# Fourier and bidirectional state-space mixer with a gated feed-forward block

A Trainium2 kernel in Tile, and a series of changes to it. Each change is traced through the code, then its result is given.

The kernel projects normalised rows to Fourier, gate, token and state columns, using weights split into high and low parts, and then walks sixteen chunks of 128 rows from the last to the first. For each chunk `state_terms` writes the forward and backward state products to `ch.off` and `ch.offb`, `skip_terms` adds the skip product, and `weights` turns the decay tiles `ch.ab` into masked score weights. `outputs_mm` gathers these in the PSUM pair `ch.yT`; gating, norms, the output projection and the residual follow. `chunk_step` interleaves work of the current, next and two previous chunks, much of it as Python generators whose advances issue a few instructions each, so the order of its calls is the issue order of the ordered engines. Tile adds the semaphores and hands each tile a slot of its tag at the first write, which the tile keeps until its last access.

## The inputs

The reference program's inputs, by name, type and shape:

~~~text
x: float32 [1, 2048, 1024]
c: float32 [1, 1024]
ctx: float32 [1, 256, 1024]
c_ctx: float32 [1024]
w_ada: float32 [1, 1024, 6144]
b_ada: float32 [1, 6144]
g_pre_mix: float32 [1, 1024]
g_post_mix: float32 [1, 1024]
g_pre_ffn: float32 [1, 1024]
g_post_ffn: float32 [1, 1024]
w_in: float32 [1, 1024, 2840]
conv_w: float32 [1, 1792, 7]
conv_b: float32 [1, 1792]
dt_bias: float32 [1, 2, 12]
a_log: float32 [1, 2, 12]
d_skip: float32 [1, 12]
g_ssd: float32 [1, 768]
w_out: float32 [1, 1024, 1024]
w_gate: float32 [1, 1024, 2816]
w_up: float32 [1, 1024, 2816]
w_down: float32 [1, 2816, 1024]
~~~

## The kernel

This version passes the check below. Parts that the changes do not touch are left out, as marked.

~~~python
import heapq
import math
from contextlib import ExitStack
from types import SimpleNamespace
import numpy as np
import concourse.bass as bass
import concourse.tile as tile
from concourse import mybir
from concourse._compat import with_exitstack
F32 = mybir.dt.float32
F32R = mybir.dt.float32r
BF16 = mybir.dt.bfloat16
I32 = mybir.dt.int32
AF = mybir.ActivationFunctionType
ALU = mybir.AluOpType
PSUM = bass.MemoryType.PSUM
DRAM = bass.MemoryType.DRAM
P = 128
D = 1024
KD = D // P
SEQ = 2048
CTX = 256
NCH = SEQ // P
HALF = 1024
ROW = 64
UF0, Z0, X0, B0, C0, DT0 = 0, 256, 1024, 1792, 2304, 2816
XB, BB, CB, ZB = 6, 4, 4, 6
NH = 12
HD = 64
NG = 4
HPG = 3
GW = HPG * HD
DFF = 2816
NF = DFF // P
EPS = 1e-6
# ... lines 36 to 59 left out
class Pace:
    def __init__(self):
        self.now, self.t, self.busy, self.heap, self.count = 0.0, 0.0, {}, [], 0
        self.window, self.hurry, self.issued, self.forced = False, False, 0, 0
# ... lines 64 to 72 left out
    def start(self, gen, delay=0.0):
        chain = SimpleNamespace(gen=gen, done=False, t=self.now + delay)
        self.push(chain)
        return chain
    def push(self, chain):
        self.count += 1
        heapq.heappush(self.heap, (chain.t, self.count, chain))
    def step(self, chain):
        self.t = chain.t
        wait = next(chain.gen, self)
        chain.done = wait is self
        chain.t = self.t + (0.0 if chain.done else wait or 0.0)
        self.t = self.now
    def due(self):
        while self.heap and self.heap[0][0] <= self.now:
            chain = heapq.heappop(self.heap)[2]
            if not chain.done:
                self.step(chain)
                if not chain.done:
                    self.push(chain)
    def drain(self, *chains):
        self.forced += 1
        for chain in chains:
            while not chain.done:
                issued = self.issued
                self.step(chain)
                if self.issued == issued and not chain.done and self.heap:
                    other = heapq.heappop(self.heap)[2]
                    if not other.done:
                        if other is not chain:
                            self.step(other)
                        if not other.done:
                            self.push(other)
        self.forced -= 1
class Paced:
    def __init__(self, engine, name, pace):
        self.engine, self.name, self.pace, self.table = engine, name, pace, None
# ... lines 110 to 131 left out
def fourier_ssd_block(ctx, tc, a):
    nc = tc.nc
    pace = Pace()
    V, S, G, T = (Paced(e, n, pace) for e, n in
# ... lines 136 to 147 left out
    cp = ctx.enter_context(tc.tile_pool(name="cp", bufs=1))
    sm = ctx.enter_context(tc.tile_pool(name="sm", bufs=1))
    dp = ctx.enter_context(tc.tile_pool(name="dp", bufs=1, space=DRAM))
    pms = ExitStack()
    pm = pms.enter_context(tc.tile_pool(name="pm", bufs=2, space=PSUM))
    ap = ctx.enter_context(tc.tile_pool(name="ap", bufs=2))
    wp = ctx.enter_context(tc.tile_pool(name="wp", bufs=2))
    gs = ExitStack()
    cq = gs.enter_context(tc.tile_pool(name="cq", bufs=1))
    g_ = gs.enter_context(tc.tile_pool(name="g", bufs=2))
    pxs = ExitStack()
    px = pxs.enter_context(tc.tile_pool(name="px", bufs=2, space=PSUM))
    def mm():
        return pm.tile([P, 2, 512], F32, tag="mm", name="mm")
    def pair():
        return px.tile([P, 2, 512], F32, tag="y", name="y", bufs=1)
    def bank():
        return px.tile([P, 512], F32, tag="a", name="a")
    def act(slot, dt=F32R, shape=(P, KD, 512)):
        return ap.tile(list(shape), dt, tag=slot, name="act" + slot)
    def scratch(name, shape):
        return dp.tile(shape, F32, tag=name, name=name)
    def wload(src, shape):
        raw = wp.tile(shape, F32, tag="raw", name="raw", bufs=4)
        dma(raw, src)
        return raw
    def wparts(raw, shape, engine=V, first=None, pool=wp, tags=("hi", "lo")):
        hi = pool.tile(shape, F32R, tag=tags[0], name="hi")
        (first.tensor_copy if first else S.copy)(hi, raw)
        lo = pool.tile(shape, F32R, tag=tags[1], name="lo")
        engine.tensor_tensor(lo, raw, hi.bitcast(F32), op=ALU.subtract)
        return hi, lo
    def wsplit(src, shape):
        return wparts(wload(src, shape), shape)
    def rsqrt_steps(ssq, n, scale, out):
        ms = sm.tile([P, n], F32, tag="rq_ms", name="rq_ms", bufs=4)
        V.tensor_scalar(ms, ssq, scale, EPS, ALU.mult, ALU.add)
        yield
        y = sm.tile([P, n], F32, tag="rq_y", name="rq_y", bufs=7)
        G.tensor_tensor(y, ms, mhalf[:, 0:n], op=ALU.pow)
        out.append(y)
        yield
    def rsqrt_cols(ssq, n, scale):
        out = []
        for _ in rsqrt_steps(ssq, n, scale, out):
            pass
        return out[0]
    def steps(gen, n=99):
        for _ in range(n):
            if next(gen, 0) == 0:
                return
    idle = iter(())
    ident = cp.tile([P, P], F32, name="ident")
    put(ident, a["k_c"][:, 0:P])
    kc = cq.tile([P, 2 * P + 24 + 256], F32, name="kc")
# ... lines 203 to 205 left out
    ones = cp.tile([P, P], F32, name="ones")
    V.memset(ones, 1.0)
    mhalf = cp.tile([P, 4], F32, name="mhalf")
    V.memset(mhalf, -0.5)
    def load_rows(pool, src, tags=("xt",) * 4):
        xt = []
        for t, rows in enumerate(src):
            xx = pool.tile([P, D], F32, tag=tags[t], name="xt", bufs=4 if tags[t] == "xt" else 2)
            dma(xx, rows)
            xt.append(xx)
        return xt
    def norm_steps(pool, xt, junk="v"):
        n = len(xt)
        ssq = pool.tile([P, 4], F32, tag="ssq", name="ssq")
        for t in range(n):
            jk = pool.tile([P, D], BF16, tag=junk, name="junk")
# ... lines 222 to 229 left out
    def modulate_steps(pool, xt, hi, lo, scol, shcol, psum, tags=("v",), share=False, ks=range(KD)):
        n = len(xt)
        w = n * P
        for k in ks:
# ... lines 234 to 236 left out
            v = pool.tile([P, 512], F32, tag=tags[k % len(tags)], name="v")
# ... lines 238 to 242 left out
    def section_rows(sec, i=0):
        base = 0 if sec == 2 else sec * HALF + i * 512
        src = ctx_d if sec == 2 else x_d
        return [src[base + t * P : base + (t + 1) * P, :] for t in range(2 if sec == 2 else 4)]
    xt0 = load_rows(g_, section_rows(0, 0)[:2])
    crow = g_.tile([16, P], F32, tag="v", name="crow")
# ... lines 249 to 254 left out
    ccol = cp.tile([P, 16], F32, name="ccol")
    V.tensor_copy(ccol, pt[:, 0:16])
    ccol2 = ccol.rearrange("p (j k) -> p k j", j=2)
    vrow = g_.tile([44, P], F32, tag="v", name="vrow")
# ... lines 259 to 262 left out
    aneg = cp.tile([P, 24], F32, name="aneg")
    put(aneg, a["a_log"].rearrange("l d h -> (l d h)").partition_broadcast(P))
    vcol = cp.tile([P, 44], F32, name="vcol")
    gpre, gssd, convb, bcol = vcol[:, 0:8], vcol[:, 8:14], vcol[:, 14:28], vcol[:, 28:44]
    c32 = g_.tile([P, KD, 32], F32, tag="lh", name="c32", bufs=1)
# ... lines 268 to 270 left out
    def ada_load(half, kb):
        src = w_ada[kb * P : (kb + 1) * P, 0 : 2 * D].rearrange("p (q h c) -> h p q c", q=2, h=2)
        dma(wa[half][kb // 4][:, kb % 4], src[half])
    mcs = cp.tile([P, 2, 16], F32, name="mcs")
# ... lines 275 to 277 left out
    def ada_block(half, kb):
        if kb == 0:
            pa[half] = pair()[:, 0, 0:256]
        for n in range(4):
            w = wa[half][kb // 4][:, kb % 4, n // 2, n % 2 * 256 : (n % 2 + 1) * 256]
            T.matmul(pa[half][32 * n : 32 * n + 32], c32[:, kb, :], w, start=kb == 0, stop=kb == KD - 1)
# ... lines 284 to 296 left out
    def ada_steps():
        for i in range(4):
            acc = g_.tile([P, D], F32, tag="adacc", name="adacc", bufs=1)
            for kb in range(KD):
                wa = wp.tile([P, D], F32, tag="raw", name="adaw", bufs=4)
# ... lines 302 to 312 left out
            br = wp.tile([1, D], F32, tag="raw", name="br", bufs=4)
# ... lines 314 to 320 left out
            if i != 1:
                gr = wp.tile([1, D], F32, tag="raw", name="gr", bufs=4)
# ... lines 323 to 329 left out
    lda = cq.tile([P, NCH, 24], F32, name="lda")
    eacs = cq.tile([P, NCH, 24], F32, name="eacs")
    dtb1 = cq.tile([P, NCH, NH], F32, name="dtb1")
    scs = cq.tile([P, NCH + 2, 24], F32, name="scs")
    hdec = cq.tile([P, NCH + 2, 24], F32, name="hdec")
# ... lines 335 to 343 left out
    def project_step(ps, w, acts, i, k):
        (hi, lo), (xh, xl, n) = w, acts
        for j, (wt, xx) in enumerate(((hi, xh), (hi, xl), (lo, xh))):
            T.matmul(ps[:, i, 0:n], wt[:, k, :], xx[:, k, 0:n], start=k == 0 and j == 0, stop=k == KD - 1 and j == 2)
# ... lines 348 to 361 left out
    def dt_section(acts, sec):
# ... lines 363 to 374 left out
        sb = g_.tile([48, HALF], F32, tag="tok", name="dt_sb")
        S.copy(sb[:, 0 : nch * P], ps[0:48].rearrange("p a b -> p (a b)")[:, 0 : nch * P])
        dtp = g_.tile([P, 6, 192], F32, tag="dtp", name="dtp", bufs=1)
        v, u, z, q, dt, da = (dtp[:, i, 0:n24] for i in range(6))
        yield
        def b24(t):
            return t.unsqueeze(1).to_broadcast([P, nch, 24])
        def v3(t):
            return t.rearrange("p (c h) -> p c h", h=24)
# ... lines 384 to 427 left out
        if sec < 2:
# ... lines 429 to 435 left out
            at = g_.tile([96, 2, P], F32, tag="v", name="dt_at")
# ... lines 437 to 441 left out
    def conv(ps, n, row, j, res):
        long = n == HALF
        u = g_.tile([P, n], F32, tag="u" if long else "l_cT", name="u")
        convs.append(u)
        S.copy(u, ps[:, 0:n])
        acc = g_.tile([P, n], F32, tag="acc" if long else "sc", name="acc")
# ... lines 448 to 464 left out
    def to_tokens(acc, n, dst, j):
        nt = n // P
        st = g_.tile([P, HALF], F32, tag="tok", name="tok")[:, 0:n]
# ... lines 468 to 475 left out
    def column_block(kind, j, sec, ps):
# ... lines 477 to 490 left out
        elif kind == "z":
            sz = g_.tile([P, HALF], F32, tag="tok", name="sz")
# ... lines 493 to 495 left out
        elif kind == "u":
            uf = g_.tile([P, HALF], F32, tag="tok", name="uf")
            S.copy(uf, ps)
            put(ufT_d[sec][j], uf)
    off = {"u": UF0, "z": Z0, "x": X0, "B": B0, "C": C0}
    def hb(t, n=HD):
        return t.unsqueeze(2).to_broadcast([P, t.shape[1], n])
    def heads(t):
        return t.rearrange("p (h e) -> p h e", e=HD)
    def weighted(ci, d, xt):
        xd = g_.tile([P, NH * HD], F32, tag="xd", name="xd", bufs=1)
        G.tensor_tensor(heads(xd), heads(xt), hb(scs[:, ci, d * NH : (d + 1) * NH]), op=ALU.mult)
        return xd
    def chunk_state(ci, d, xd, bt, h_prev, h, ahead=None):
        es = slice(d * NH, (d + 1) * NH)
        if h_prev is not None:
# ... lines 512 to 528 left out
    def new_h():
        return g_.tile([P, NH * HD], F32, tag="h", name="h")
    hstate = {"f": None, "b": None}
    hbfin_d = scratch("hbfin", [P, NH * HD])
    def load_tok(c):
        sec, i = (2, c - NCH) if c >= NCH else divmod(c, 8)
        xt = g_.tile([P, NH * HD], F32, tag="l_x", name="l_x")
        dma(xt, xtok_d[sec][i])
        bt = g_.tile([P, BB * P], F32, tag="l_b", name="l_b")
        dma(bt, btok_d[sec][i])
        return xt, bt
    def scan_steps(sec):
        if sec == 2:
# ... lines 542 to 548 left out
            h = g_.tile([P, NH * HD], F32, tag="dtp", name="hc", bufs=1)
# ... lines 550 to 568 left out
    def spare():
        yield
        while not (pace.hurry or pace.forced) and pace.busy["DVE"] > pace.now + 1.2:
            yield 0.1
# ... lines 573 to 586 left out
    def fourier_steps():
        tt = act("B", F32, (P, 4, 4, 256))
        wk = act("B", F32, (P, 4, 4, 256))
        for fb in range(2):
# ... lines 591 to 619 left out
            for p in range(4):
                kf = g_.tile([P, 4, 2, P], F32, tag="xt", name="kf", bufs=4)
                dma(kf, a["k_f"][:, p])
                gg = g_.tile([P, 4, 256], F32, tag="xt", name="gg", bufs=4)
# ... lines 624 to 633 left out
    def group(kind, sec):
        return [(kind, j, sec) for j in range({"z": ZB, "u": 2, "x": XB, "B": BB, "C": CB}[kind])]
# ... lines 636 to 646 left out
    def modulated(sec, xt, slot, *how):
        s = 1 if sec == 2 else 0
        hi, lo = act(slot), act(slot)
        return (hi, lo, len(xt) * P), modulate_steps(g_, xt, hi, lo, scc[:, s, :], shc[:, s, :], *how)
    wraw, wq = {}, {}
    def want(bi):
        if bi < len(blocks) and blocks[bi][0] != "dt":
            kind, j, sec = blocks[bi]
            c0 = off[kind] + j * P
            wraw[bi] = wload(w_in[:, :, c0 : c0 + P], [P, KD, P])
    def split(bi, *engines, **where):
        if bi in wraw:
            wq[bi] = wparts(wraw.pop(bi), [P, KD, P], *engines, **where)
        yield
    PAIRS = ((3, 2), (1, 0))
    NJ = NF // 2
    GATE_UP = (w_gate, w_up)
    def sequence(p, j):
        if p == 0 and j == 0:
            return [(0, 0), (1, 0), (0, 4), (0, 1), (0, 2), (0, 3), (0, 6), (1, 4), (0, 5), (1, 1), (1, 2), (1, 3), (1, 5), (1, 6)]
        return [(m, i) for m in range(2) for i in range(7)]
# ... lines 668 to 671 left out
    def quad_load(j, m, h):
        if (j, m, h) not in quads and j < 2 * NJ:
            c = 256 * (j % NJ)
            quads[j, m, h] = wload(GATE_UP[m][:, 4 * h : 4 * h + 4, c : c + 256], [P, 4, 256])
    def quad(j, m, r, h):
        quad_load(j, m, h)
        return quads[j, m, h][:, :, r * P : (r + 1) * P]
    def weight_block(j, m, i):
# ... lines 680 to 683 left out
        if i in (1, 3) and key not in sums:
            s1, s2 = (ta[0].tile([P, 4, P], F32, tag="ws", name="ws", bufs=3) for _ in range(2))
# ... lines 686 to 692 left out
        s = ta[0].tile([P, 4, P], F32, tag="ws", name="ws", bufs=3)
# ... lines 694 to 699 left out
    def make(kind, p, j, m, i):
# ... lines 701 to 704 left out
        w = wp.tile([P, 2, 4, P], F32R, tag=("hi", "lo")[pos[1] % 2], name="wa")
# ... lines 706 to 712 left out
    ORDER = ((1, 2, 6, 7, 4, 5, 3), (1, 6, 7, 4, 5, 3, 2))
    PIECE = {1: 0, 2: 1, 4: 2, 5: 3, 6: 4, 7: 5, 3: 6}
    SHARE = (("A", (11, 0), (11, 1)), ("A", (21, 0), (21, 1)), ("q", (11, 2), (22, 2)), ("B", (21, 2), (12, 2)),
# ... lines 716 to 719 left out
    def qslot(shape, dt=F32):
        return ff.p3.tile(list(shape), dt, tag="q", name="slot")
# ... lines 722 to 732 left out
    def hidden_loads(ahead):
        while hpos[0] < min(hpos[1] + ahead + 1, 14 * ((NJ + 1) // 2)):
            pi, f2 = divmod(hpos[0], (NJ + 1) // 2)
            p, i = divmod(pi, 7)
            n = min(2, NJ - 2 * f2)
            raw = wp.tile([P, 2, 512], F32, tag="raw", name="hraw", bufs=4)
            dma(raw[:, 0:n], hgate_d[p][f2][:, 0:n, PIECE[ORDER[p][i]]])
            hraw[pi, f2] = raw
            hpos[0] += 1
    def down_parts(p, i, f):
        hpos[1] = (7 * p + i) * ((NJ + 1) // 2) + f // 2
        hidden_loads(3 if f % 2 == 0 else 2)
        def block(b):
            return wblock[p, (b, f // 4)][:, f % 4]
        def temp():
            return ta[0].tile([P, 512], F32, tag="ws", name="wt", bufs=3)
        def sub(engine, out, x, y):
            engine.tensor_tensor(out, x, y, op=ALU.subtract)
            return out
# ... lines 752 to 764 left out
        w = wp.tile([P, 2, 512], F32R, tag=("hi", "lo")[pos[1] % 2], name="wd")
# ... lines 766 to 769 left out
        h = ta[0].tile([P, 2, 512], F32R, tag=tag, name="hd", bufs=bufs)
# ... lines 771 to 773 left out
    def fetch(n):
        while pos[1] < min(pos[0] + n, len(stream)):
            ready[pos[1]] = make(*stream[pos[1]])
            pos[1] += 1
    def next_w():
        fetch(4)
        pos[0] += 1
        return ready.pop(pos[0] - 1)
    x2_d = [scratch(f"x2{c}", [P, D]) for c in range(NCH)]
    mcol = cp.tile([P, 16], F32, name="mcol")
    wo_hi, wo_lo, hs = [], [], {}
    ordered = {mybir.EngineType.PE, mybir.EngineType.DVE, mybir.EngineType.Activation, mybir.EngineType.Pool}
    def chunk_loads(c, fourier=True):
        ch = SimpleNamespace(c=c)
# ... lines 788 to 790 left out
        ch.hf = g_.tile([P, NH * HD], F32, tag="lh", name="l_h", bufs=1)
        dma(ch.hf, hin_d[c])
        ch.bT = g_.tile([P, BB, P], F32, tag="v", name="l_bT")
        dma(ch.bT, bT_d[s].rearrange("g n q -> n g q")[:, :, cs])
        ch.cT = g_.tile([P, CB, P], F32, tag="l_cT", name="l_cT")
        dma(ch.cT, cT_d[s].rearrange("g n q -> n g q")[:, :, cs])
        off = g_.tile([P, D], F32, tag="u", name="off")
        ch.off = off[:, 0 : NH * HD]
        ch.fch = off[:, NH * HD :].rearrange("p (j q) -> p j q", j=2)
        if fourier:
            fourier_load(ch)
        return ch
    def fourier_load(ch):
        for j in range(2):
            dma(ch.fch[:, j, :], fT_d[j][:, ch.c * P : (ch.c + 1) * P])
    def gate_load(ch):
        s, i = divmod(ch.c, 8)
        src = szT_d[s].rearrange("j f q -> f j q")[:, :, i * P : (i + 1) * P]
        ch.sz = g_.tile([P, ZB, P], F32, tag="tok", name="l_sz")
        if last_sz:
            dma(ch.sz[:, 0 : ZB - 1, :], src[:, 0 : ZB - 1, :])
            S.copy(ch.sz[:, ZB - 1, :], last_sz.pop()[:, i * P : (i + 1) * P])
        else:
            dma(ch.sz, src)
    def decay_loads(ch):
        s, i = divmod(ch.c, 8)
        av = acs_d[s][i * 24 : (i + 1) * 24].rearrange("(d h) q -> d h q", d=2)
        ch.ab = []
        for g in range(NG):
            ab = g_.tile([P, 2, HPG, P], F32, tag="xt", name="ab", bufs=4)
            for d in range(2):
                dma(ab[:, d], av[d, g * HPG : (g + 1) * HPG].partition_broadcast(P))
            ch.ab.append(ab)
    def fourier_split(ch):
        ch.yh = wp.tile([P, KD, P], F32R, tag="hi", name="yh")
        ch.yl = wp.tile([P, KD, P], F32R, tag="lo", name="yl")
        S.copy(ch.yh[:, 0:2, :], ch.fch)
        G.tensor_tensor(ch.yl[:, 0:2, :], ch.fch, ch.yh[:, 0:2, :].bitcast(F32), op=ALU.subtract)
    def state_prep(ch):
        ch.h = hs["b"]
        if ch.c > 0:
            ch.xd = weighted(ch.c, 1, ch.xt)
            hs["b"] = new_h()
            G.tensor_tensor(heads(hs["b"]), heads(ch.h), hb(hdec[:, ch.c, NH:]), op=ALU.mult)
    def scores(ch):
        ps = bank()
        for g in range(NG):
            T.matmul(ps[:, g * P : (g + 1) * P], ch.bT[:, g, :], ch.cT[:, g, :], start=True, stop=True)
        yield
        ch.sc = g_.tile([P, NG, P], F32, tag="sc", name="sc")
        S.copy(ch.sc.rearrange("p g q -> p (g q)"), ps)
        dg = g_.tile([P, NG, P], F32, tag="v", name="dg")
        ch.ds = g_.tile([P, NG], F32, tag="ds", name="ds")
        for g in range(NG):
            V.scalar_tensor_tensor(dg[:, g], ps[:, g * P : (g + 1) * P], 1.0, ident, ALU.mult, ALU.mult,
                                   accum_out=ch.ds[:, g : g + 1])
    def state_terms(ch):
        ch.offb = g_.tile([P, NH * HD], F32, tag="adacc", name="offb", bufs=1)
        def products(out, h, hh):
            for gg in range(2):
                g = 2 * hh + gg
                T.matmul(out[:, gg * GW : (gg + 1) * GW], ch.cT[:, g, :], h[:, g * GW : (g + 1) * GW],
                         start=True, stop=True)
        for hh in range(2):
            ps = bank()
            products(ps, ch.hf, hh)
            V.tensor_tensor(heads(ch.off[:, hh * 2 * GW : (hh + 1) * 2 * GW]), heads(ps[:, 0 : 2 * GW]),
                            hb(eacs[:, ch.c, hh * 6 : hh * 6 + 6]), op=ALU.mult)
            yield
        ps = pair()
        for hh in range(2):
            products(ps[:, hh, :], ch.h, hh)
        V.tensor_tensor(ch.offb.rearrange("p (a h e) -> p a h e", a=2, e=HD),
                        ps[:, :, 0 : 2 * GW].rearrange("p a (h e) -> p a h e", e=HD),
                        eacs[:, ch.c, NH:].rearrange("p (a h) -> p a h", a=2).unsqueeze(3).to_broadcast([P, 2, 6, HD]),
                        op=ALU.mult)
        yield
        if ch.c > 0:
            for hh in range(2):
                ps = bank()
                for gg in range(2):
                    g = 2 * hh + gg
                    T.matmul(ps[:, gg * GW : (gg + 1) * GW], ch.bt[:, g * P : (g + 1) * P],
                             ch.xd[:, g * GW : (g + 1) * GW], start=True, stop=True)
                hv = hs["b"][:, hh * 2 * GW : (hh + 1) * 2 * GW]
                V.tensor_tensor(hv, hv, ps[:, 0 : 2 * GW], op=ALU.add)
                yield
    def skip_terms(ch):
        dq = g_.tile([P, NH], F32, tag="dq", name="dq")
        V.tensor_tensor(dq.rearrange("p (g r) -> p g r", r=HPG), dtb1[:, ch.c, :].rearrange("p (g r) -> p g r", r=HPG),
                        ch.ds.unsqueeze(2).to_broadcast([P, NG, HPG]), op=ALU.mult)
        V.tensor_tensor(dq, dq, dsk, op=ALU.add)
        yield
        xq = g_.tile([P, NH * HD], F32, tag="xd", name="xq", bufs=1)
        G.tensor_tensor(heads(xq), heads(ch.xt), hb(dq), op=ALU.mult)
        yield
        V.tensor_tensor(ch.offb, ch.offb, xq, op=ALU.add)
        yield
    def decay_shift(ch, g):
        for d in range(2):
            for r in range(HPG):
                e = d * NH + g * HPG + r
                S.activation(ch.ab[g][:, d, r, :], ch.ab[g][:, d, r, :], AF.Identity, bias=lda[:, ch.c, e : e + 1])
    def decay_pick(ch, g):
        w = ch.ab[g][:, 1]
        V.copy_predicated(w, tri[0].bitcast(I32).unsqueeze(1).to_broadcast([P, HPG, P]), ch.ab[g][:, 0])
        S.activation(w, w, AF.Exp)
    def decay_scores(ch, g):
        w = ch.ab[g][:, 1]
        V.tensor_tensor(w, w, ch.sc[:, g, :].unsqueeze(1).to_broadcast([P, HPG, P]), op=ALU.mult)
    def weights(ch):
        decay_shift(ch, 0)
        yield
        for g in range(NG):
            if g + 1 < NG:
                decay_shift(ch, g + 1)
            decay_pick(ch, g)
            yield
            if g > 0:
                decay_scores(ch, g - 1)
                yield
        decay_scores(ch, NG - 1)
        yield
    def outputs_mm(ch):
        ch.yT = pair().rearrange("p a b -> p (a b)")
        for o in (ch.off, ch.offb):
            for j in range(XB):
                T.matmul(ch.yT[:, j * P : (j + 1) * P], o[:, j * P : (j + 1) * P], ident,
                         start=o is ch.off and j % 4 == 0, stop=False, is_transpose=True)
        for h in range(NH):
            T.matmul(ch.yT[(h % 2) * HD : (h % 2 + 1) * HD, (h // 2) * P : (h // 2 + 1) * P],
                     ch.xt[:, h * HD : (h + 1) * HD], ch.ab[h // HPG][:, 1, h % HPG, :],
                     start=False, stop=h in (6, 7, NH - 2, NH - 1))
    def gate(ch):
        ch.yg = g_.tile([P, ZB, P], F32, tag="acc", name="yg")
        V.tensor_tensor(ch.yg.rearrange("p j q -> p (j q)"), ch.yT[:, 0 : ZB * P],
                        ch.sz.rearrange("p j q -> p (j q)"), op=ALU.mult)
        S.copy(ch.yh[:, 2:, :], ch.yg)
    def gate_split(ch):
        V.tensor_tensor(ch.yl[:, 2:, :], ch.yg, ch.yh[:, 2:, :].bitcast(F32), op=ALU.subtract)
        ch.sq = ch.off.rearrange("p (j q) -> p j q", j=ZB)
        S.activation(ch.sq, ch.yg, AF.Square)
    def square_sums(ch):
        sq = ch.sq
        V.tensor_tensor(sq[:, 0:3], sq[:, 0:3], sq[:, 3:6], op=ALU.add)
        V.tensor_tensor(sq[:, 0], sq[:, 0], sq[:, 1], op=ALU.add)
        V.tensor_tensor(sq[:, 0], sq[:, 0], sq[:, 2], op=ALU.add)
    def out_mm(ps, ch, ks, n, of=None):
        of = of or ks
        for k in ks:
            for j, (a_, w_) in enumerate(((ch.yh, wo_hi[n]), (ch.yl, wo_hi[n]), (ch.yh, wo_lo[n]))):
                T.matmul(ps[:, n, :], a_[:, k, :], w_[:, k, :], start=k == of[0] and j == 0,
                         stop=k == of[-1] and j == 2)
    def fourier_mm(ch):
        ch.pf = mm()
        for n in range(2):
            out_mm(ch.pf, ch, (0, 1), n)
    def fourier_out(ch):
        if ch.c > 0:
            ch.o = wp.tile([P, D], F32, tag="raw", name="o", bufs=4)
        S.copy(ch.o, ch.pf.rearrange("p a b -> p (a b)"))
    def group_norm(ch):
        ps = bank()
        T.matmul(ps[:, 0:1], ch.sq[:, 0], ones[:, 0:1], start=True, stop=True)
        ch.r1 = []
        return rsqrt_steps(ps[:, 0:1], 1, 1.0 / (NH * HD), ch.r1)
    def mix_out(ch, pool=g_, tag="v"):
        V.scalar_tensor_tensor(ch.o, ch.py.rearrange("p a b -> p (a b)"), ch.r1[0], ch.o, ALU.mult, ALU.add)
        jk = pool.tile([P, D], BF16, tag=tag, name="jk", bufs=2 if pool is g_ else 4)
        sq = sm.tile([P, 1], F32, tag="sq1", name="sq1", bufs=2)
        S.activation(jk, ch.o, AF.Square, accum_out=sq)
        ch.r2 = []
        return rsqrt_steps(sq, 1, 1.0 / D, ch.r2)
    def mix_scale(ch):
        V.scalar_tensor_tensor(ch.o, ch.o, ch.r2[0], hs["gmix"], ALU.mult, ALU.mult)
    def residual_load(ch):
        if ch.c > 1:
            ch.xr = wp.tile([P, D], F32, tag="raw", name="xr", bufs=4) if ch.c > 2 else g_.tile([P, D], F32, tag="acc", name="xr")
        dma(ch.xr, x_d[ch.c * P : (ch.c + 1) * P, :])
    def residual(ch, engine):
        engine.tensor_tensor(ch.xr, ch.xr, ch.o, op=ALU.add)
        dma(x2_d[ch.c], ch.xr)
    def tile_norm(t, pair, xf, pool, tag, bufs):
        r, q = divmod(t, 4)
        xn = pool.tile([P, D], F32, tag=tag, name="xn", bufs=bufs)
        dma(xn, x2_d[4 * pair[r] + 3 - q])
        sq = sm.tile([P, 1], F32, tag="sq2", name="sq2", bufs=2)
        jk = xf[r][:, :, (3 - q) * P : (4 - q) * P]
        yield
        S.activation(jk, xn.rearrange("p (k q) -> p k q", k=KD), AF.Square, accum_out=sq)
        yield
        rs = rsqrt_cols(sq, 1, 1.0 / D)
        yield
        V.tensor_scalar(xn, xn, rs, None, ALU.mult)
        normed[t] = xn
    def tile_modulate(t, xn, xf, psum, n):
        r, q = divmod(t, 4)
        out = xf[r][:, :, (3 - q) * P : (4 - q) * P]
        for kk in range(0, KD, n):
            ps = psum()
            for k in range(n):
                T.transpose(ps[:, k * P : (k + 1) * P], xn[:, (kk + k) * P : (kk + k + 1) * P], ident)
            yield
            for k in range(n):
                S.activation(out[:, kk + k, :], ps[:, k * P : (k + 1) * P], AF.Identity,
                             bias=mcol[:, kk + k : kk + k + 1], scale=mcol[:, 8 + kk + k : 9 + kk + k])
    normed = {}
    def norms():
        for t in sorted(prep):
            steps(prep[t], 1)
    EARLY = 4
    TILE_AT = (13, 12, 10, 9, 7, 6, 4, 3)
    prep = {}
    last_sz = []
    def chunk_front(ch):
        state_prep(ch)
        yield 2.0
        steps(scores(ch))
        yield
        yield from state_terms(ch)
        yield
        yield from skip_terms(ch)
    def chunk_step(c, ch, nx, pv, ppv):
# ... lines 1014 to 1016 left out
        if nx:
            decay_loads(nx)
            gate_load(nx)
        r2 = mix_out(pv) if pv else idle
        w = st = sk = score = idle
        if nx:
            score = scores(nx)
            next(score)
            w, st, sk = weights(nx), state_terms(nx), skip_terms(nx)
        gate(ch)
        steps(score)
        gate_split(ch)
        steps(r2)
# ... lines 1030 to 1032 left out
        fourier_mm(ch)
        steps(wo_rest.pop() if wo_rest else idle)
        fourier_out(ch)
        steps(w, 1)
        steps(st, 2)
        steps(sk, 1)
        norms()
        steps(st, 1)
        steps(w, 1)
        steps(st, 1)
        steps(w, 1)
        steps(st)
        steps(sk, 1)
        square_sums(ch)
        steps(w, 2)
        ch.py = mm()
        out_mm(ch.py, ch, range(2, KD), 0)
        md = idle
        if c + 2 in TILE_AT:
            t = TILE_AT.index(c + 2)
            steps(prep.pop(t))
            md = tile_modulate(t, normed.pop(t), xf, lambda: mm().rearrange("p a b -> p (a b)"), KD)
            next(md)
        out_mm(ch.py, ch, range(2, 2 + EARLY), 1, range(2, KD))
        r1 = group_norm(ch)
        if pv:
            residual_load(pv)
        steps(w, 2)
        steps(sk)
        steps(w)
        norms()
        steps(r1)
        if nx:
            fourier_split(nx)
        steps(md)
        if c in TILE_AT:
            t = TILE_AT.index(c)
            prep[t] = tile_norm(t, PAIRS[0], xf, *((wp, "raw", 4) if t % 2 else (g_, "acc", 2)))
            next(prep[t])
        out_mm(ch.py, ch, range(2 + EARLY, KD), 1, range(2, KD))
    def last_step(ch, pv, ppv):
        outputs_mm(ch)
        gate(ch)
        gate_split(ch)
        r2 = mix_out(pv)
        square_sums(ch)
        mix_scale(ppv)
# ... lines 1080 to 1083 left out
        out_mm(ch.py, ch, range(2, KD), 0)
        r1 = group_norm(ch)
        feed_forward(ch, pv)
        steps(r1)
        steps(r2)
        out_mm(ch.py, ch, range(2, KD), 1)
    def wo_load(n, kp):
        raw = wp.tile([P, 2, 512], F32, tag="raw", name="wo", bufs=4)
        dma(raw, w_out[2 * kp * P : 2 * (kp + 1) * P, n * 512 : (n + 1) * 512].rearrange("(k p) c -> p k c", p=P))
        return raw
    def load_wo(n, slot):
        wo_hi.append(act(slot))
        wo_lo.append(act(slot))
        for kp in range(KD // 2):
            raw = wo_raw.pop(0) if n else wo_load(n, kp)
            for kk in range(2):
                k = 2 * kp + kk
# ... lines 1101 to 1105 left out
        if n == 0:
            wo_raw.extend(wo_load(1, kp) for kp in range(KD // 2))
    wo_raw, wo_rest = [], []
    def begin_outputs():
        hs["b"] = new_h()
        dma(hs["b"], hbfin_d)
    def post_mix_rows():
        hs["gmix"] = g_.tile([P, D], F32, tag="dtp", name="gmix", bufs=1)
        dma(hs["gmix"], mods_d[0].rearrange("a d -> (a d)").partition_broadcast(P))
        mr = g_.tile([16, P], F32, tag="v", name="mr")
        dma(mr[0:8, :], mods_d[1].rearrange("a (k p) -> (a k) p", p=P))
        dma(mr[8:16, :], mods_d[2].rearrange("a (k p) -> (a k) p", p=P))
        pt = bank()
        T.transpose(pt[:, 0:16], mr, ident[0:16, 0:16])
        V.tensor_copy(mcol, pt[:, 0:16])
    pend = []
# ... lines 1122 to 1132 left out
    with tc.manual_schedule(engines=ordered):
        mrow = g_.tile([P, 256], F32, tag="l_b", name="mrow")
        nm0 = norm_steps(g_, xt0, "sc")
        steps(nm0, 2)
        for kb in range(4):
            ada_block(0, kb)
            if kb == 1:
                pt = bank()
                T.transpose(pt[:, 0:44], vrow, ident[0:44, 0:44])
                V.tensor_copy(vcol, pt[:, 0:44])
        steps(nm0)
        wide = [g_.tile([P, 2, 512], F32, tag=tag, name="xT", bufs=1) for tag in ("dtp", "adacc")]
        xT = [w[:, i, :] for w in wide for i in range(2)]
        xT += [g_.tile([P, 512], F32, tag=tag, name="xT", bufs=bufs) for tag, bufs in (("xd", 1), ("h", 2), ("h", 2), ("l_x", 2))]
        for k in range(KD):
            ps = bank()
            for t in range(4):
                T.transpose(ps[:, t * P : (t + 1) * P], xt0[t][:, k * P : (k + 1) * P], ident)
            (S.copy if k % 2 else V.tensor_copy)(xT[k], ps)
            for kb in {0: (4, 5), 2: (6,), 3: (7,)}.get(k, ()):
                ada_block(0, kb)
            if k == 3:
# ... lines 1155 to 1162 left out
        dtraw = g_.tile([P, KD, 24], F32, tag="l_x", name="dtraw")
        dma(dtraw, w_in[:, :, DT0 : DT0 + 24])
        dma(kc, a["k_c"][:, P:])
        convw = cq.tile([P, 14, 7], F32, name="convw")
        dma(convw, a["conv_w"].rearrange("l (j p) k -> p (l j) k", p=P))
        dtb = cq.tile([P, 24], F32, name="dtb")
        dma(dtb, a["dt_bias"].rearrange("l d h -> (l d h)").partition_broadcast(P))
        dsk = cq.tile([P, NH], F32, name="dsk")
        want(6)
        dma(dsk, a["d_skip"].rearrange("l h -> (l h)").partition_broadcast(P))
        def modulate0(k):
            v = g_.tile([P, 512], F32, tag=("v", "l_cT")[k % 2], name="v")
            S.activation(v, xT[k], AF.Identity, bias=shc[:, 0, k : k + 1], scale=scc[:, 0, k : k + 1])
            V.tensor_copy(hi0[:, k], v)
            (G if k % 2 else V).tensor_tensor(lo0[:, k], v, hi0[:, k].bitcast(F32), op=ALU.subtract)
        pz = [mm(), mm()]
        nm1, nm2 = norm_steps(g_, xt1, "sc"), norm_steps(g_, xt2, "sc")
        for bi in first:
            for k in range(4):
# ... lines 1182 to 1188 left out
                project_step(pz[bi % 2], wq[bi], acts[0][0], bi // 2, k)
                for kb in {1: (0, 1), 2: (2,), 3: (3,), 4: (4,), 5: (5,), 6: (6,), 7: (7,)}.get(q, ()):
                    ada_block(1, kb)
                if q == 7:
                    mrow = g_.tile([P, 256], F32, tag="l_b", name="mrow")
# ... lines 1194 to 1198 left out
                if q == 6:
                    S.activation(aneg, aneg, AF.Exp)
                    V.tensor_scalar(aneg, aneg, -1.0, None, ALU.mult)
        w48 = g_.tile([P, KD, 48], F32R, tag="lh", name="w48", bufs=1)
        turn = [0]
        def next_bank():
            turn[0] += 1
            return pair()[:, 0, :] if turn[0] % 3 == 0 else bank()
# ... lines 1207 to 1210 left out
        def gates(bi, i):
            sz = g_.tile([P, 512], F32, tag="l_b", name="sz")
            S.activation(sz, pz[bi % 2][:, bi // 2, :], AF.Silu)
            put(szT_d[0][bi][:, i * 512 : (i + 1) * 512], sz)
# ... lines 1215 to 1245 left out
        def after(bi, n):
            i = nth[bi] + n
            return plain[i] if i < len(plain) else nblk
        def section_chain(i, slot_free):
# ... lines 1250 to 1253 left out
            hi, lo = act("CA"[i]), act("CA"[i])
            acts[1].append((hi, lo, 512))
            chain = [pace.start(modulate_steps(g_, xt, hi, lo, scc[:, 0, :], shc[:, 0, :], bank, ("v",), True, range(o, KD, 2)))
                     for o in range(2)]
            yield from when(lambda: all(c.done for c in chain), ())
        def when(ready, gen):
            while not ready():
                yield 0.5
            yield from gen
        def settled(kinds, sec):
            return all(b in chains and chains[b].done for b in range(2, nblk) if blocks[b][0] in kinds and blocks[b][2] == sec)
# ... lines 1265 to 1272 left out
        def late_steps():
            fourier_load(pend[0])
            decay_loads(pend[0])
            late.append(pace.start(load_wo(0, "B"), 4.0))
            yield from when(lambda: hasattr(pend[0], "sc"), weights(pend[0]))
        late = []
        acts[1] = []
# ... lines 1280 to 1282 left out
        while bi < nblk:
# ... lines 1284 to 1295 left out
            if (kind, j, sec) == ("x", 1, 0):
                prep1[0] = pace.start(section_chain(0, lambda: True))
            if (kind, j, sec) == ("C", 0, 0):
                pace.drain(prep1[0])
# ... lines 1300 to 1316 left out
            if bi == plain[-3]:
# ... lines 1318 to 1320 left out
                begin_outputs()
                pend.append(chunk_loads(NCH - 1, False))
                front = pace.start(chunk_front(pend[0]), 5.0)
                wts = pace.start(when(lambda: fnet.done, late_steps()), 1.0)
            if bi == plain[-2]:
                pace.hurry = True
            if bi == plain[-1]:
                pace.due()
                pace.drain(fnet, front, wts)
                pace.drain(*late)
                wo1 = load_wo(1, "C")
            if after(bi, 1) == first1:
                ps = project(wq.pop(bi), acts[sec], lambda: begun.update({1: True}))
            elif bi == plain[-1]:
                ps = project(wq.pop(bi), acts[sec], beside=wo1)
            else:
                ps = project(wq.pop(bi), acts[sec])
            finish_block(bi, ps)
            if kind == "x" and j == XB - 1:
                scan[sec] = pace.start(when(lambda sec=sec: settled("xB", sec), scan_steps(sec)), 8.0)
            bi += 1
# ... lines 1342 to 1344 left out
        wo_rest.append(wo1)
# ... lines 1346 to 1351 left out
        def feed_forward(ch, pv):
            gs.close()
            ff.p3 = ctx.enter_context(tc.tile_pool(name="p3", bufs=3, reuse_waits="tile"))
            ta.append(ctx.enter_context(tc.tile_pool(name="ta", bufs=2, reuse_waits="tile")))
# ... lines 1356 to 1361 left out
            rows = ff.p3.tile([P, 4, D], F32, tag="q", name="rows")
# ... lines 1363 to 1372 left out
        def slot(i=None):
            tag = "qBCBqqC"[turn[0] % 7 if i is None else i]
            turn[0] += i is None
            if tag == "q":
                return ff.p3.tile([P, 2, 4, 512], F32R, tag="q", name="slot")
            return act(tag, F32R, (P, 2, 4, 512))
        def mbank(tag="m"):
            return ff.pac.tile([P, 512], F32, tag=tag, name="m" + tag, bufs=3 if tag == "m" else 1)
        def parts_into(sl, src, engine=V):
            S.copy(sl[:, 0], src)
            engine.tensor_tensor(sl[:, 1], src, sl[:, 0].bitcast(F32), op=ALU.subtract)
        class Blocks:
            def __init__(self, xf, pool, tag):
                self.xf, self.pool, self.tag, self.slots = xf, pool, tag, {}
            def place(self, i, fixed=None):
                self.slots[i] = slot(fixed)
            def sum(self, i):
# ... lines 1390 to 1392 left out
                elif i == 1:
                    self.t2 = [self.pool.tile([P, 2, 512], F32, tag=self.tag, name="t2") for _ in range(2)]
# ... lines 1395 to 1413 left out
        def gate_up(p, blocks, step, last):
            late = idle
            for j in range(NJ):
                apart = p == 0 and j == 0
# ... lines 1418 to 1422 left out
                sg = None
                st = [SimpleNamespace() for _ in range(2)]
                for m, i in sequence(p, j):
                    s = st[m]
                    if i in (1, 2, 3):
                        s.b = getattr(s, "b", {})
                        s.b[i] = mbank()
                    ps = b1[m] if i in (0, 4) else s.b[{5: 2, 6: 3}.get(i, i)]
                    w, x = next_w(), blocks.slots[i]
                    for k in range(4):
# ... lines 1433 to 1435 left out
                    if i in (3, 4) and m == 0 and sg is None:
                        sg = [ta[0].tile([P, 2, 512], F32, tag="sg", name="sg", bufs=3) for _ in range(2)]
                    if i == 0:
                        s.u2 = ta[0].tile([P, 512], F32, tag="u", name="u2", bufs=4)
# ... lines 1440 to 1442 left out
                    elif i == 2:
                        s.u3 = ta[0].tile([P, 512], F32, tag="u", name="u3", bufs=4)
                        V.tensor_tensor(s.u3, s.u2, ps, op=ALU.add)
                    else:
# ... lines 1447 to 1453 left out
                        else:
# ... lines 1455 to 1458 left out
                            else:
                                c = u if i != 5 else ta[0].tile([P, 512], F32, tag="u", name="c", bufs=4)
# ... lines 1461 to 1471 left out
        def hidden(p, j, sg, last):
            (a11, a21), (a12, a22) = ((sg[r][:, 0], sg[r][:, 1]) for r in range(2))
            s = ta[0].tile([P, 4, 512], F32, tag="hs", name="hs", bufs=1)
# ... lines 1475 to 1494 left out
        ff.pac = pas.enter_context(tc.tile_pool(name="pac", bufs=1, space=PSUM, reuse_waits="tile"))
# ... lines 1496 to 1505 left out
        def beside():
            steps(pre[0], 2)
# ... lines 1508 to 1519 left out
        def last1(i):
            if i == 0:
                hidden_loads(1)
            if i in (2, 4):
                down_load(0, (11, 21)[i // 4], 2)
# ... lines 1525 to 1552 left out
    def early():
        xs_step[0] += 1
        if xs_step[0] in (85, 95, 105, 115):
            down_load(0, *((11, 0), (11, 1), (21, 0), (21, 1))[(xs_step[0] - 85) // 10])
# ... lines 1557 to 1559 left out
    pb = ctx.enter_context(tc.tile_pool(name="pb", bufs=8, space=PSUM, reuse_waits="tile"))
    gffn = [ta[0].tile([P, 512], F32, tag="u", name="gffn", bufs=4) for _ in range(2)]
# ... lines 1562 to 1564 left out
    def squares(src, sq, t, n):
        jk = ta[0].tile([P, 512], BF16, tag="u", name="jk", bufs=4)
        S.activation(jk, src, AF.Square, accum_out=sq[:, t, n : n + 1])
    def rows_load(p, r):
        ff.x2 = act("C", F32, (P, 4, D))
        b = PAIRS[p][r]
        for t in range(4):
            dma(ff.x2[:, t], x2_d[4 * b + t])
    def finish(p, r, o, sq):
        ss = ta[0].tile([P, 4], F32, tag="fss", name="fss", bufs=2)
# ... lines 1575 to 1586 left out
    def finish_last(p, o, sq, acc):
        b = PAIRS[p][0]
        for t in range(4):
            sq1 = ta[0].tile([P, 1], F32, tag="fsq1", name="fsq1", bufs=4)
            jk = ta[0].tile([P, 512], BF16, tag="u", name="jk", bufs=4)
            S.activation(jk, acc[t], AF.Square, accum_out=sq1)
            ss = ta[0].tile([P, 1], F32, tag="fss1", name="fss1", bufs=4)
# ... lines 1594 to 1597 left out
            y = wp.tile([P, D], F32, tag="raw", name="y", bufs=4)
# ... lines 1599 to 1623 left out
    def down(p, prev):
# ... lines 1625 to 1627 left out
        for pos_, i in enumerate(order):
            begin, keep = i in (1, 6, 7, 5), i in (2, 4, 3)
            if begin:
                banks = [pb.tile([P, 512], F32, tag="b", name="b") for _ in range(4)]
# ... lines 1632 to 1654 left out
            if i == 1:
                ff.o1 = qslot((P, 4, D))
                sq1, sq2 = (ta[0].tile([P, 4, 2], F32, tag="fsq", name="fsq", bufs=3) for _ in range(2))
# ... lines 1658 to 1692 left out
_INS = ["x", "c", "ctx", "c_ctx", "w_ada", "b_ada", "g_pre_mix", "g_post_mix", "g_pre_ffn", "g_post_ffn", "w_in",
        "conv_w", "conv_b", "dt_bias", "a_log", "d_skip", "g_ssd", "w_out", "w_gate", "w_up", "w_down"]
def kernel(**inputs):
# ... lines 1696 to 1700 left out
    for name in _INS + list(consts):
        arr = np.ascontiguousarray(consts[name] if name in consts else inputs[name])
        arrays[f"in_{name}_dram"] = arr
        args[name] = nc.dram_tensor(f"in_{name}_dram", arr.shape, mybir.dt.from_np(arr.dtype), kind="ExternalInput").ap()
    args["out"] = nc.dram_tensor("out_0_dram", (1, SEQ, D), F32, kind="ExternalOutput").ap()
# ... lines 1706 to 1710 left out
~~~

## The check

Each version is built for the chip and then run in the instruction-level simulator with its race detector on. The run must end, and the outputs must be finite and agree with the reference within bounds. A version can fail by a data race (a PSUM bank conflict among them), a semaphore race, a deadlock, NaN or inf, wrong values, a read of memory that it has not written, or a refusal by the build. The simulator fills memory that was never written with NaN and refuses most reads of bytes that still belong to an earlier tile. Tile gives a tile its slot at its first write; tiles of one tag take their slots in the order in which the code first writes them, while other ready work may be reordered; a deadlock over slots is found when the kernel is built.

## Change 1, to the kernel above

~~~diff
--- before.py
+++ after.py
@@ -881,11 +881,9 @@
                         ch.ds.unsqueeze(2).to_broadcast([P, NG, HPG]), op=ALU.mult)
         V.tensor_tensor(dq, dq, dsk, op=ALU.add)
         yield
-        xq = g_.tile([P, NH * HD], F32, tag="xd", name="xq", bufs=1)
-        G.tensor_tensor(heads(xq), heads(ch.xt), hb(dq), op=ALU.mult)
-        yield
-        V.tensor_tensor(ch.offb, ch.offb, xq, op=ALU.add)
-        yield
+        G.tensor_tensor(ch.off, ch.off, ch.offb, op=ALU.add)
+        G.tensor_tensor(heads(ch.offb), heads(ch.xt), hb(dq), op=ALU.mult)
+        G.tensor_tensor(ch.off, ch.off, ch.offb, op=ALU.add)
     def decay_shift(ch, g):
         for d in range(2):
             for r in range(HPG):
@@ -913,10 +911,8 @@
         yield
     def outputs_mm(ch):
         ch.yT = pair().rearrange("p a b -> p (a b)")
-        for o in (ch.off, ch.offb):
-            for j in range(XB):
-                T.matmul(ch.yT[:, j * P : (j + 1) * P], o[:, j * P : (j + 1) * P], ident,
-                         start=o is ch.off and j % 4 == 0, stop=False, is_transpose=True)
+        for j in range(XB):
+            T.matmul(ch.yT[:, j * P : (j + 1) * P], ch.off[:, j * P : (j + 1) * P], ident, start=j % 4 == 0, stop=False, is_transpose=True)
         for h in range(NH):
             T.matmul(ch.yT[(h % 2) * HD : (h % 2 + 1) * HD, (h // 2) * P : (h // 2 + 1) * P],
                      ch.xt[:, h * HD : (h + 1) * HD], ch.ab[h // HPG][:, 1, h % HPG, :],
@@ -1038,11 +1034,11 @@
         steps(sk, 1)
         norms()
         steps(st, 1)
+        steps(sk)
         steps(w, 1)
         steps(st, 1)
         steps(w, 1)
         steps(st)
-        steps(sk, 1)
         square_sums(ch)
         steps(w, 2)
         ch.py = mm()
@@ -1057,8 +1053,6 @@
         r1 = group_norm(ch)
         if pv:
             residual_load(pv)
-        steps(w, 2)
-        steps(sk)
         steps(w)
         norms()
         steps(r1)
~~~

The change folds `ch.offb` and the skip product into `ch.off` on the Pool engine, drops the `xq` tile, transposes only `ch.off` in `outputs_mm`, and finishes `sk` earlier in `chunk_step`. Two things are to be checked: whether `state_terms` has written `ch.offb` before the resumed `skip_terms` adds and overwrites it, and whether `ch.yT` still receives every term once, under correct `start` flags.

`state_terms` yields after each forward half, after the multiply that writes `ch.offb`, and, where `ch.c > 0`, twice more for the state update. `chunk_step` issues `steps(st, 2)`, then `steps(sk, 1)`, which stops after `dq`, then `steps(st, 1)`, the third advance, which writes `ch.offb`. The inserted `steps(sk)` comes next, so the three Pool instructions are issued behind all of `ch.off` and `ch.offb`, and Tile orders them by those tiles. The overwrite of `ch.offb` stands after the add that read it. For the first chunk, `chunk_front` exhausts `state_terms` before `skip_terms`.

`ch.off` then holds the forward, backward and skip terms once each. The six transposes take 128 columns apiece: j = 0 to 3 fill one 512-column bank, j = 4 and 5 start the other, and `start=j % 4 == 0` marks the first of each. By the Trainium skill, "PSUM — Partial Sum Buffer", a start clears the written bits of the whole bank, so the following transposes overwrite and the twelve head matmuls add. Every term enters `ch.yT` once.

Verdict: it passes the check.

Result: the version passed the check.

## Change 2, on top of change 1

This one passes the check and is taken as given; a later change starts from it.

~~~diff
--- before.py
+++ after.py
@@ -1039,6 +1039,7 @@
         steps(st, 1)
         steps(w, 1)
         steps(st)
+        steps(sk, 1)
         square_sums(ch)
         steps(w, 2)
         ch.py = mm()
~~~

## Change 3, on top of change 1

~~~diff
--- before.py
+++ after.py
@@ -839,11 +839,8 @@
         yield
         ch.sc = g_.tile([P, NG, P], F32, tag="sc", name="sc")
         S.copy(ch.sc.rearrange("p g q -> p (g q)"), ps)
-        dg = g_.tile([P, NG, P], F32, tag="v", name="dg")
-        ch.ds = g_.tile([P, NG], F32, tag="ds", name="ds")
-        for g in range(NG):
-            V.scalar_tensor_tensor(dg[:, g], ps[:, g * P : (g + 1) * P], 1.0, ident, ALU.mult, ALU.mult,
-                                   accum_out=ch.ds[:, g : g + 1])
+        ch.dg = g_.tile([P, NG, P], F32, tag="v", name="dg")
+        G.tensor_tensor(ch.dg, ch.sc, ident.unsqueeze(1).to_broadcast([P, NG, P]), op=ALU.mult)
     def state_terms(ch):
         ch.offb = g_.tile([P, NH * HD], F32, tag="adacc", name="offb", bufs=1)
         def products(out, h, hh):
@@ -876,9 +873,11 @@
                 V.tensor_tensor(hv, hv, ps[:, 0 : 2 * GW], op=ALU.add)
                 yield
     def skip_terms(ch):
+        ds = g_.tile([P, NG], F32, tag="ds", name="ds")
+        V.reduce_sum(ds, ch.dg, axis=mybir.AxisListType.X)
         dq = g_.tile([P, NH], F32, tag="dq", name="dq")
         V.tensor_tensor(dq.rearrange("p (g r) -> p g r", r=HPG), dtb1[:, ch.c, :].rearrange("p (g r) -> p g r", r=HPG),
-                        ch.ds.unsqueeze(2).to_broadcast([P, NG, HPG]), op=ALU.mult)
+                        ds.unsqueeze(2).to_broadcast([P, NG, HPG]), op=ALU.mult)
         V.tensor_tensor(dq, dq, dsk, op=ALU.add)
         yield
         G.tensor_tensor(ch.off, ch.off, ch.offb, op=ALU.add)
@@ -975,9 +974,12 @@
         yield
         S.activation(jk, xn.rearrange("p (k q) -> p k q", k=KD), AF.Square, accum_out=sq)
         yield
-        rs = rsqrt_cols(sq, 1, 1.0 / D)
-        yield
-        V.tensor_scalar(xn, xn, rs, None, ALU.mult)
+        yield
+        yield
+        rs = []
+        for _ in rsqrt_steps(sq, 1, 1.0 / D, rs):
+            yield
+        V.tensor_scalar(xn, xn, rs[0], None, ALU.mult)
         normed[t] = xn
     def tile_modulate(t, xn, xf, psum, n):
         r, q = divmod(t, 4)
@@ -992,9 +994,10 @@
                              bias=mcol[:, kk + k : kk + k + 1], scale=mcol[:, 8 + kk + k : 9 + kk + k])
     normed = {}
     def norms():
-        for t in sorted(prep):
+        for t in sorted(k for k in prep if k != "tn"):
             steps(prep[t], 1)
-    EARLY = 4
+        steps(prep.get("tn", idle), 1)
+    EARLY = 1
     TILE_AT = (13, 12, 10, 9, 7, 6, 4, 3)
     prep = {}
     last_sz = []
@@ -1019,28 +1022,29 @@
             score = scores(nx)
             next(score)
             w, st, sk = weights(nx), state_terms(nx), skip_terms(nx)
+        steps(score)
         gate(ch)
-        steps(score)
         gate_split(ch)
-        steps(r2)
         if ppv:
             mix_scale(ppv)
             residual(ppv, G if nx else V)
+        steps(r2, 2)
         fourier_mm(ch)
-        steps(wo_rest.pop() if wo_rest else idle)
+        steps(w, 1)
         fourier_out(ch)
-        steps(w, 1)
-        steps(st, 2)
-        steps(sk, 1)
-        norms()
-        steps(st, 1)
+        steps(r2, 2)
+        for i in range(4):
+            steps(st, 1)
+            if i == 1:
+                steps(sk, 1)
+            steps(r2, 1)
+            norms()
         steps(sk)
-        steps(w, 1)
-        steps(st, 1)
-        steps(w, 1)
-        steps(st)
+        for _ in range(2):
+            steps(w, 1)
+            steps(st, 1)
+            norms()
         square_sums(ch)
-        steps(w, 2)
         ch.py = mm()
         out_mm(ch.py, ch, range(2, KD), 0)
         md = idle
@@ -1053,9 +1057,16 @@
         r1 = group_norm(ch)
         if pv:
             residual_load(pv)
-        steps(w)
-        norms()
+        steps(w, 1)
+        steps(r2, 2)
+        steps(w, 1)
+        for _ in range(6):
+            steps(r1, 2)
+            steps(w, 1)
+            steps(r2, 1)
+            norms()
         steps(r1)
+        steps(r2)
         if nx:
             fourier_split(nx)
         steps(md)
@@ -1099,7 +1110,7 @@
                 yield
         if n == 0:
             wo_raw.extend(wo_load(1, kp) for kp in range(KD // 2))
-    wo_raw, wo_rest = [], []
+    wo_raw = []
     def begin_outputs():
         hs["b"] = new_h()
         dma(hs["b"], hbfin_d)
@@ -1336,7 +1347,7 @@
         fourier_split(pend[0])
         pace.window = None
         pace.drain(chains[plain[-1]], chains[plain[-2]])
-        wo_rest.append(wo1)
+        prep["tn"] = wo1
         post_mix_rows()
         xf = [act("A", F32) for _ in range(2)]
         ch, pv, ppv = pend[0], None, None
~~~

The change computes the score diagonal on the Pool engine with a later `V.reduce_sum`, spreads `r2`, `r1`, `w` and `tile_norm` over finer steps, and advances `wo1` through `norms()` as `prep["tn"]`. Two things are to be checked: whether `wo1` has written each block of `wo_hi[1]` and `wo_lo[1]` before `out_mm` reads it, and whether `ch.dg` keeps its "v" slot until `V.reduce_sum` reads it.

`fourier_mm(ch)` reads blocks 0 and 1 of `wo_hi[1]` and `wo_lo[1]`. In the version it starts from, which passes, that call already stood before the drain of `wo_rest`, so both blocks are written before `chunk_step`, and at most k = 2 to 7 remain. A `norms()` advances `prep["tn"]` to the `yield` that closes the `for kk in range(2):` body. Six calls precede the read of k = 2, the only block that `EARLY = 1` admits, and six more precede k = 3 to 7: twelve advances for six blocks. `ch.o` can take the "raw" slot of the load behind blocks 0 and 1, whose reads are already issued.

Pool writes `ch.dg` in `steps(score)` from `ch.sc`, which is in SBUF, and `V.reduce_sum` reads it at `i == 1`. None of the calls between creates a "v" tile, and Tile frees the slot only after that read. `steps(sk)` follows the fourth advance of `st`, past the third, which writes `ch.offb`. `w` gets 11 advances for nine yields, and `steps(r2, 2)` fills `pv.r2` one chunk step before its reader.

Verdict: it passes the check.

Result: the version passed the check.

## Change 4, on top of change 1

~~~diff
--- before.py
+++ after.py
@@ -881,9 +881,11 @@
                         ch.ds.unsqueeze(2).to_broadcast([P, NG, HPG]), op=ALU.mult)
         V.tensor_tensor(dq, dq, dsk, op=ALU.add)
         yield
-        G.tensor_tensor(ch.off, ch.off, ch.offb, op=ALU.add)
-        G.tensor_tensor(heads(ch.offb), heads(ch.xt), hb(dq), op=ALU.mult)
-        G.tensor_tensor(ch.off, ch.off, ch.offb, op=ALU.add)
+        xq = g_.tile([P, NH * HD], F32, tag="xd", name="xq", bufs=1)
+        G.tensor_tensor(heads(xq), heads(ch.xt), hb(dq), op=ALU.mult)
+        yield
+        V.tensor_tensor(ch.offb, ch.offb, xq, op=ALU.add)
+        yield
     def decay_shift(ch, g):
         for d in range(2):
             for r in range(HPG):
~~~

The change makes `skip_terms` write the skip product to an `xq` tile of tag "xd" again and add it into `ch.offb`, leaving `outputs_mm` and the `chunk_step` order as they are. Two things are to be checked: whether `outputs_mm` brings every term held in `ch.off` and `ch.offb` into `ch.yT`, and whether `xq` can take the single "xd" slot given where `state_terms` reads `ch.xd`.

After this diff `ch.off` holds only the forward product from `state_terms`. The backward product and the skip product meet in `ch.offb`, through `V.tensor_tensor(ch.offb, ch.offb, xq, op=ALU.add)`. `outputs_mm` is left as in the version it starts from: six transposes of `ch.off[:, j * P : (j + 1) * P]`, then twelve head matmuls that read `ch.xt` and `ch.ab`. No matmul reads `ch.offb`. `gate` multiplies `ch.yT` as it stands, so every chunk loses its backward state term and its skip term, the first one too, because `chunk_front` runs the same generator.

`xq` is first written inside `steps(sk)`, ahead of the fourth and fifth advances of `st`, whose matmuls read `ch.xd` from the single "xd" slot. Pool waits there for them. They are the next Tensor instructions, and they need `ch.bt`, `ch.xd` and banks whose Vector reads were issued earlier, none of which waits for `xq`. The slot therefore comes free and the kernel ends, with a wrong mixer output.

Verdict: it gives wrong values.

Result: the version gave wrong values.

~~~text
output 0 (1, 2048, 1024): relative error 4.654e-01 (under 2e-2 is asked for); farthest at (0, 1376, 695): -0.6166336536407471 for 6.923478126525879
~~~

## Change 5, on top of change 3

~~~diff
--- before.py
+++ after.py
@@ -974,12 +974,9 @@
         yield
         S.activation(jk, xn.rearrange("p (k q) -> p k q", k=KD), AF.Square, accum_out=sq)
         yield
-        yield
-        yield
-        rs = []
-        for _ in rsqrt_steps(sq, 1, 1.0 / D, rs):
-            yield
-        V.tensor_scalar(xn, xn, rs[0], None, ALU.mult)
+        rs = rsqrt_cols(sq, 1, 1.0 / D)
+        yield
+        V.tensor_scalar(xn, xn, rs, None, ALU.mult)
         normed[t] = xn
     def tile_modulate(t, xn, xf, psum, n):
         r, q = divmod(t, 4)
~~~

The change makes `tile_norm` compute its reciprocal root in one call of `rsqrt_cols` again, with fewer yields before the scaling. Two things are to be checked: whether `normed[t]` is set from a completed `rs` before `tile_modulate` takes it, and whether the `rq_ms` and `rq_y` tiles keep their slots while `r1` and `r2` are advanced between calls of `norms()`.

`rsqrt_cols` loops over `rsqrt_steps` to its end and returns `out[0]`, so `rs` names a written tile before `tile_norm` yields again. The next advance issues `V.tensor_scalar(xn, xn, rs, None, ALU.mult)` and sets `normed[t]`. The generator now has three yields. However far `norms()` has brought it, `steps(prep.pop(t))` allows 99 more advances, and `normed.pop(t)` is evaluated on the line below it, so the entry is always there.

A `rq_ms` tile is read by the `pow` of the following advance. `steps(r2, 2)`, the first `steps(r1, 2)` and `rsqrt_cols` each take both advances in one call, so no root is half made when `norms()` is called, and the four `rq_ms` slots suffice. Of `rq_y`, `pv.r2[0]` lives until the next step's `mix_scale` and `ch.r1[0]` until the next `mix_out`. `prep` holds at most two numbered tiles, begun one and two steps earlier, with one root each. That is four of `bufs=7`, and Tile keeps each slot until its reader.

Verdict: it passes the check.

Result: the version passed the check.

## Change 6, on top of change 3

~~~diff
--- before.py
+++ after.py
@@ -1057,16 +1057,11 @@
         r1 = group_norm(ch)
         if pv:
             residual_load(pv)
-        steps(w, 1)
-        steps(r2, 2)
-        steps(w, 1)
-        for _ in range(6):
-            steps(r1, 2)
-            steps(w, 1)
-            steps(r2, 1)
-            norms()
+        steps(w, 2)
+        steps(sk)
+        steps(w)
+        norms()
         steps(r1)
-        steps(r2)
         if nx:
             fourier_split(nx)
         steps(md)
~~~

The change replaces the interleaved tail of `chunk_step` with drains of `w`, `sk` and `r1` and a single `norms()`, removing the tail steps of `r2`. Two things are to be checked: whether the remaining `norms()` calls bring `prep["tn"]` far enough that `wo_hi[1]` and `wo_lo[1]` are written before the last `out_mm` reads them, and whether `pv.r2` is filled before `mix_scale` reads it.

`fourier_mm(ch)` stands ahead of every `norms()` in the step and reads blocks 0 and 1 of `wo_hi[1]` and `wo_lo[1]`. The version it starts from has the same order there and passes, so these two are written before `chunk_step` begins, and k = 2 to 7, six blocks, are the most that `prep["tn"]` has left. `load_wo` yields at the end of its `for kk in range(2):` body, so an advance carries one block. The untouched loops call `norms()` 4 + 2 = 6 times before the read of k = 2, and the single call kept in the tail makes seven before `out_mm(ch.py, ch, range(2 + EARLY, KD), 1, range(2, KD))` reads k = 3 to 7.

`rsqrt_steps` appends its tile on the second advance, and `steps(r2, 2)` above `fourier_mm(ch)` makes both, so `pv.r2` is filled there. `mix_scale` reads it one chunk step later, when `pv` has become `ppv`; the removed calls met a finished root. `steps(w)` and `steps(r1)` drain theirs, `sk` was already at its end, and `steps(prep.pop(t))` completes each `tile_norm`.

Verdict: it passes the check.

Result: the version passed the check.

## Change 7, on top of change 2

~~~diff
--- before.py
+++ after.py
@@ -911,8 +911,10 @@
         yield
     def outputs_mm(ch):
         ch.yT = pair().rearrange("p a b -> p (a b)")
-        for j in range(XB):
-            T.matmul(ch.yT[:, j * P : (j + 1) * P], ch.off[:, j * P : (j + 1) * P], ident, start=j % 4 == 0, stop=False, is_transpose=True)
+        for o in (ch.off, ch.offb):
+            for j in range(XB):
+                T.matmul(ch.yT[:, j * P : (j + 1) * P], o[:, j * P : (j + 1) * P], ident,
+                         start=o is ch.off and j % 4 == 0, stop=False, is_transpose=True)
         for h in range(NH):
             T.matmul(ch.yT[(h % 2) * HD : (h % 2 + 1) * HD, (h // 2) * P : (h // 2 + 1) * P],
                      ch.xt[:, h * HD : (h + 1) * HD], ch.ab[h // HPG][:, 1, h % HPG, :],
@@ -1034,7 +1036,6 @@
         steps(sk, 1)
         norms()
         steps(st, 1)
-        steps(sk)
         steps(w, 1)
         steps(st, 1)
         steps(w, 1)
@@ -1054,6 +1055,8 @@
         r1 = group_norm(ch)
         if pv:
             residual_load(pv)
+        steps(w, 2)
+        steps(sk)
         steps(w)
         norms()
         steps(r1)
~~~

The change makes `outputs_mm` transpose both `ch.off` and `ch.offb` into `ch.yT`, and moves the draining `steps(sk)` from before the later `st` steps to after `residual_load`. Two things are to be checked: whether each term that `skip_terms` leaves in `ch.off` and `ch.offb` enters `ch.yT` exactly once, and whether `skip_terms` ends after `state_terms` writes `ch.offb` and before `outputs_mm`.

`skip_terms` is the Pool form of the version it starts from. It adds `ch.offb` into `ch.off`, overwrites `ch.offb` with the skip product `ch.xt` times `dq`, and adds that into `ch.off` as well. At its end `ch.off` holds forward + backward + skip, and `ch.offb` still holds skip. The new loop `for o in (ch.off, ch.offb):` transposes both into the same six blocks of `ch.yT`. Only the `ch.off` pass carries `start`, so the second pass adds to it. `ch.yT` therefore receives forward and backward once and skip twice, in all 768 columns.

The order of `skip_terms` is sound. Its first advance, `steps(sk, 1)` after `steps(st, 2)`, stops behind `dq`. The second, `steps(sk, 1)` below the draining `steps(st)`, finds `ch.offb` written, issues all three Pool instructions and ends. The moved `steps(sk)` meets an exhausted generator, and `outputs_mm` follows in the next step. No buffer is read too early; each chunk carries one skip term too many through the gate and the output projection.

Verdict: it gives wrong values.

Result: the version gave wrong values.

~~~text
output 0 (1, 2048, 1024): relative error 5.028e-02 (under 2e-2 is asked for); farthest at (0, 2034, 816): -3.7693681716918945 for -5.42993688583374
~~~

## Change 8, on top of change 3

~~~diff
--- before.py
+++ after.py
@@ -1022,9 +1022,10 @@
             score = scores(nx)
             next(score)
             w, st, sk = weights(nx), state_terms(nx), skip_terms(nx)
+        gate(ch)
         steps(score)
-        gate(ch)
         gate_split(ch)
+        steps(r2)
         if ppv:
             mix_scale(ppv)
             residual(ppv, G if nx else V)
~~~

The change issues `gate(ch)` before `steps(score)` again and drains `r2` in full before `mix_scale(ppv)`, leaving the later partial steps of `r2` in place. Two things are to be checked: whether `ch.sc` and `ch.dg` are written before `decay_scores` and `V.reduce_sum` read them, and whether `pv.r2` is filled once and keeps its `rq_y` slot until `mix_scale` reads it.

`scores` has one yield, after its matmuls. `next(score)` issues those, and `steps(score)` then issues the `S.copy` into `ch.sc` and the Pool multiply into `ch.dg`. `gate(ch)` in front of it touches `ch.yT`, `ch.sz`, `ch.yg` and `ch.yh` of the current chunk and none of the next chunk's score tiles. `steps(score)` still stands above the first `steps(w, 1)` and above `steps(sk, 1)` at `i == 1`, so `decay_scores` and `V.reduce_sum` are issued after both writes.

`steps(r2)` makes the two advances of `rsqrt_steps` and meets its end, so `out.append(y)` happens once; the later `steps(r2, 2)` and `steps(r2, 1)` get the default 0 and return. `pv.r2[0]` is read by `mix_scale(ppv)` in the following step, now behind that step's own `steps(r2)`. In between come the root of `ch.r1`, at most two roots for the tiles in `prep`, and the next `r2`. That is four further `rq_y` tiles, five with this one, against `bufs=7`, and Tile holds the slot until `mix_scale` has read it.

Verdict: it passes the check.

Result: the version passed the check.

## Change 9, on top of change 1

~~~diff
--- before.py
+++ after.py
@@ -911,8 +911,10 @@
         yield
     def outputs_mm(ch):
         ch.yT = pair().rearrange("p a b -> p (a b)")
-        for j in range(XB):
-            T.matmul(ch.yT[:, j * P : (j + 1) * P], ch.off[:, j * P : (j + 1) * P], ident, start=j % 4 == 0, stop=False, is_transpose=True)
+        for o in (ch.off, ch.offb):
+            for j in range(XB):
+                T.matmul(ch.yT[:, j * P : (j + 1) * P], o[:, j * P : (j + 1) * P], ident,
+                         start=o is ch.off and j % 4 == 0, stop=False, is_transpose=True)
         for h in range(NH):
             T.matmul(ch.yT[(h % 2) * HD : (h % 2 + 1) * HD, (h // 2) * P : (h // 2 + 1) * P],
                      ch.xt[:, h * HD : (h + 1) * HD], ch.ab[h // HPG][:, 1, h % HPG, :],
@@ -1034,7 +1036,6 @@
         steps(sk, 1)
         norms()
         steps(st, 1)
-        steps(sk)
         steps(w, 1)
         steps(st, 1)
         steps(w, 1)
@@ -1053,9 +1054,10 @@
         r1 = group_norm(ch)
         if pv:
             residual_load(pv)
+        steps(w, 2)
+        steps(r1)
         steps(w)
         norms()
-        steps(r1)
         if nx:
             fourier_split(nx)
         steps(md)
~~~

The change makes `outputs_mm` transpose both `ch.off` and `ch.offb`, removes the `steps(sk)` call from `chunk_step`, and drains `r1` before the last steps of `w`. Two things are to be checked: whether `skip_terms(nx)` runs to its end before `outputs_mm` reads its results, and whether each forward, backward and skip term enters `ch.yT` exactly once.

In the version it starts from, `chunk_step` advances `sk` at two places: `steps(sk, 1)` after `steps(st, 2)`, and the `steps(sk)` that this diff removes. The first advance ends at the `yield` behind `dq`. The three Pool instructions stand below that yield, and no other line of `chunk_step` or `last_step` resumes the generator. For every chunk prepared as `nx`, `dq` is computed and never used, `ch.off` stays the forward term and `ch.offb` the backward term.

The restored loop over `(ch.off, ch.offb)` brings forward and backward into `ch.yT` once each, but nothing carries the skip product there: the head matmuls read only `ch.xt` and `ch.ab`. The first chunk, c = 15, has the opposite fault. `chunk_front` runs `skip_terms` to its end, so `ch.off` holds all three terms and `ch.offb` the skip product, which enters twice. Both faults meet in the same comparison; the missing skip term covers fifteen of the sixteen chunks. The earlier `steps(r1)` changes no value.

Verdict: it gives wrong values.

Result: the version gave wrong values.

~~~text
output 0 (1, 2048, 1024): relative error 4.451e-01 (under 2e-2 is asked for); farthest at (0, 1299, 695): -5.235535621643066 for 2.292124032974243
~~~
